# A change to a kernel

A Trainium2 kernel in raw Bass. Each change is traced through the code before it is run; then its result is given, and at the end why.

## The inputs

From the reference program:

~~~python
D_MODEL = 1024
BATCH = 1
SEQ = 256
DEPTH = 2
N_MIXERS = 2
CONV_WIDTH = 3
MLA_HEADS = 8
Q_LORA = 384
KV_LORA = 256
QK_NOPE = 128
QK_ROPE = 64
QK_HEAD = QK_NOPE + QK_ROPE
V_HEAD = 128
ROPE_THETA = 10000.0
ATTN_BLOCK = 128
PEER_HEADS = 8
PEER_KEYS = 128
PEER_EXPERTS = PEER_KEYS * PEER_KEYS
PEER_DKEY = 256
PEER_HALF = PEER_DKEY // 2
PEER_TOPK = 16
PEER_CHUNK = 128
NORM_EPS = 1e-6
kernel_name = "hybrid_shortconv_mla_peer_adaln"
_drawn_inputs = setup_inputs
def setup_inputs(seed: int = 0) -> dict:
    key = jax.random.key(seed)
    ks = jax.random.split(key, 24)
    f32 = jnp.float32
    n_conv = (DEPTH + N_MIXERS - 1) // N_MIXERS
    n_mla = DEPTH // N_MIXERS
    D = D_MODEL
    def nrm(k, shape, std):
        return jax.random.normal(k, shape, f32) * std
    def gain(k, shape):
        return 1.0 + 0.02 * jax.random.normal(k, shape, f32)
    x = jax.random.normal(ks[0], (BATCH, SEQ, D), f32)
    c = jax.random.normal(ks[1], (BATCH, D), f32)
    positions = jnp.broadcast_to(jnp.arange(SEQ, dtype=jnp.int32)[None, :], (BATCH, SEQ))
    return {
        "x": x,
        "c": c,
        "positions": positions,
        "tok_norm": gain(ks[2], (DEPTH, D)),
        "ch_norm": gain(ks[3], (DEPTH, D)),
        "ada_w": nrm(ks[4], (DEPTH, D, 6 * D), 0.5 * D ** -0.5),
        "ada_b": nrm(ks[5], (DEPTH, 6 * D), 0.02),
        "conv_in_w": nrm(ks[6], (n_conv, D, 3 * D), D ** -0.5),
        "conv_w": nrm(ks[7], (n_conv, CONV_WIDTH, D), CONV_WIDTH ** -0.5),
        "conv_out_w": nrm(ks[8], (n_conv, D, D), D ** -0.5),
        "mla_in_w": nrm(ks[9], (n_mla, D, Q_LORA + KV_LORA + QK_ROPE), D ** -0.5),
        "q_a_norm": gain(ks[10], (n_mla, Q_LORA)),
        "kv_a_norm": gain(ks[11], (n_mla, KV_LORA)),
        "q_b_w": nrm(ks[12], (n_mla, Q_LORA, MLA_HEADS * QK_HEAD), Q_LORA ** -0.5),
        "kv_b_w": nrm(ks[13], (n_mla, KV_LORA, MLA_HEADS * (QK_NOPE + V_HEAD)), KV_LORA ** -0.5),
        "q_norm": gain(ks[14], (n_mla, QK_HEAD)),
        "k_norm": gain(ks[15], (n_mla, QK_HEAD)),
        "mla_out_w": nrm(ks[16], (n_mla, MLA_HEADS * V_HEAD, D), (MLA_HEADS * V_HEAD) ** -0.5),
        "peer_q_w": nrm(ks[17], (DEPTH, D, PEER_HEADS * PEER_DKEY), D ** -0.5),
        "peer_subkeys": nrm(ks[18], (DEPTH, PEER_HEADS, 2, PEER_KEYS, PEER_HALF), PEER_HALF ** -0.5),
        "peer_u": nrm(ks[19], (DEPTH, PEER_EXPERTS, D), D ** -0.5),
        "peer_v": nrm(ks[20], (DEPTH, PEER_EXPERTS, D), 0.5),
    }
def setup_inputs(seed=0):
    import zlib
    import numpy as np
    out = dict(_drawn_inputs(seed))
    spreads = {}
    factors = {'tok_norm': 3.017,
     'ch_norm': 19.67,
     'q_a_norm': 8.0,
     'kv_a_norm': 8.0,
     'q_norm': 8.0,
     'k_norm': 8.0}
    for name, (base, spread) in spreads.items():
        noise = np.random.default_rng([zlib.crc32(name.encode()), seed]).standard_normal(out[name].shape)
        drawn = base * np.exp(spread * noise) if base else spread * noise
        out[name] = __import__('jax').numpy.asarray(drawn.astype(out[name].dtype))
    for name, factor in factors.items():
        out[name] = (out[name] * factor).astype(out[name].dtype)
    return out
~~~

## The kernel

This version passes the check below. Parts that the changes do not touch are left out, as marked.

~~~python
from contextlib import ExitStack
import numpy as np
import concourse.bass as bass
from concourse import mybir
F32 = mybir.dt.float32
F32R = mybir.dt.float32r
BF16 = mybir.dt.bfloat16
F16 = mybir.dt.float16
U32 = mybir.dt.uint32
I32 = mybir.dt.int32
ALU = mybir.AluOpType
ACT = mybir.ActivationFunctionType
AX = mybir.AxisListType
P = 128
D = 1024
KB = D // P
T = 256
TT = T // P
HEADS = 8
# ... lines 20 to 22 left out
KEYS, TOPK = 128, 16
PAIRS = 2 * HEADS
SEL = HEADS * TOPK
EPS = 1e-6
QK_HEAD = NOPE + ROPE
RAW = 4
HI, LO = 4, 2
HI_LEAD = HI - 1
ADA = 6
ADA_FIRST = 40
QUART = KEYS // 4
AHEAD = QUART
GT = 16
DUP = 4
AFTER = (1, 2, 3, 5, 6, 7)
SEARCH = [p for h in range(HEADS) for p in [("q", 2 * h), ("q", 2 * h + 1)] + ([("u", AFTER.index(h))] if h in AFTER else [])]
# ... lines 39 to 44 stand in the diff
def groups_after(j):
    n = AHEAD - EARLY - SCATTER
    return range((j - SCATTER) * FIRST // n, (j - SCATTER + 1) * FIRST // n)
QUAD = 4
CANDS = 64
# ... lines 50 to 73 left out
WIDTHS = {BASE["q_b"] + _j: 2 * Q_LORA for _j in range(6)} | {BASE["k_b"] + _j: 2 * KV_LORA for _j in range(4)}
# ... lines 75 to 83 left out
def program(nc, xT_in, c_in, pos_in, vec_in, con_in, ada_in, pan_in, key_in, iota_in, u_in, v_in, out):
    ctx = ExitStack()
    with ctx:
        def sb(name, shape, dt=F32):
            return ctx.enter_context(nc.sbuf_tensor(name, shape, dt))
        def sem(name):
            return ctx.enter_context(nc.semaphore(name))
# ... lines 91 to 95 left out
        mod = sb("mod", [P, 96])
        ada_sum = sb("ada_sum", [P, 4])
        gain = sb("gain", [P, KB])
        raw = sb("raw", [P, RAW, D])
        w_hi = sb("w_hi", [P, HI, D], F32R)
# ... lines 101 to 105 left out
        arena = sb("arena", [P, 2 * QUART * T])
# ... lines 107 to 122 left out
        act32 = ring_g[:, 0:2048]
# ... lines 124 to 157 left out
        lat = act32[:, 512:512 + 5 * T]
# ... lines 159 to 161 left out
        topv = arena[:, 0:TT * 2 * TOPK]
# ... lines 163 to 165 left out
        dec_f = [arena[:, 2048 + t * SEL * QUAD:2048 + (t + 1) * SEL * QUAD].bitcast(BF16) for t in range(TT)]
        keyx = arena[:, 12288:12288 + TT * SEL].bitcast(BF16)
        row_f = arena[:, 12544:12544 + TT * SEL]
        col_f = arena[:, 12800:12800 + TT * SEL]
# ... lines 170 to 176 stand in the diff
        best_v = arena[:, 10752:11008].rearrange("p (t n) -> p t n", t=TT)
        best_p = arena[:, 11008:11264].bitcast(U32).rearrange("p (t n) -> p t n", t=TT)
        gate = arena[:, 11264:11520].rearrange("p (t n) -> p t n", t=TT)
        dec_u = arena[:, 11520:12032].bitcast(U32).rearrange("p (x n) -> p x n", x=2)
        keys = arena[:, 8192:8192 + PAIRS * KEYS]
        yrow = arena[:, 0:TT * D]
        banks = lambda b, n: ctx.enter_context(nc.psum_tensor(f"bank{b}", [P, n * 512], F32))
# ... lines 184 to 186 left out
        PAN = ps[0:2]
# ... lines 188 to 193 left out
        BC = (SC[0], SC[1], STAT, SC[0], SC[1])
# ... lines 195 to 211 left out
        landed = [sem(f"panel_landed{i}") for i in range(RAW)]
        hi_done = sem("panel_hi_ready")
        lo_done = sem("panel_lo_ready")
        pan_done = sem("panel_multiplied")
        pair_lo_used = sem("lo_panel_of_pair_used")
        evac = {n: sem(f"evacuated_{n}") for n, _ in STAGES}
# ... lines 218 to 242 left out
        sc_done = sem("key_scores_ready")
        sc_used = sem("key_scores_used")
        gate_in = sem("gate_exponents_ready")
        gate_exp = sem("gate_exp_ready")
# ... lines 247 to 252 stand in the diff
        gate_parts = sem("gate_parts_ready")
        gates_spread = sem("gate_parts_repeated")
        gate_copied = sem("turned_gates_copied")
        hot_ready = sem("one_hots_ready")
# ... lines 257 to 259 left out
        pan_read = [sem(f"bank_read{l}") for l in range(2)]
# ... lines 261 to 306 left out
        def ring(stage, j, unroll=0, it=0):
            i = BASE[stage] + j
            step = unroll // RAW * 16
            return i % RAW, i % LO, it * step + 16 * (i // RAW + 1), it * unroll + (i + 1)
        @block.sync
        def _(sp):
            def load(src, index, stage, j, unroll=0, it=0, width=D):
                slot, _, _, n = ring(stage, j, unroll, it)
                sp.wait_ge(lo_done, n)
                sp.dma_start(raw[:, slot, 0:width], src[bass.ds(index, 1), :, 0:width].rearrange("o p n -> p (o n)")
                             ).then_inc(landed[slot], 16)
            def load_panel(stage, j, unroll=0, it=0, width=D):
                load(pan_in, it * unroll + (DENSE[stage] + j), stage, j, unroll, it, width)
            def load_ada(n, row, slot):
                sp.wait_ge(ada_used, n + 1)
                sp.dma_start(ada[:, slot, :], ada_in[bass.ds(row, 1)].rearrange("o p n -> p (o n)")
                             ).then_inc(ada_landed[slot], 16)
            def load_experts(l):
                k0 = KEYS * l
                for i, (kind, n) in enumerate(SEARCH):
                    load(*((pan_in, DENSE[f"peer_q{l}"] + n) if kind == "q" else (u_in, k0 + n)), f"sel{l}", i)
                if l == 0:
# ... lines 329 to 334 stand in the diff
                        for e in range(4):
                            v = k0 + q * QUART + e
                            load(u_in, it * 4 + (v + AHEAD), f"mix{l}", 64 * q + 2 * e, 8, it)
                            load(v_in, it * 4 + v, f"mix{l}", 64 * q + 2 * e + 1, 8, it)
                for first in (0, 4):
                    with sp.Fori(first, first + 4) as it:
                        for j in range(4):
                            load(v_in, it * 4 + (k0 + 3 * QUART + j), f"last{l}", j, 4, it)
                    if l == 0 and first == 0:
                        sp.wait_ge(g_done, 2 + 64)
                        sp.dma_start(posi, pos_in.partition_broadcast(P)).then_inc(s_pos, 16)
            sp.dma_start(crow[:], c_in.partition_broadcast(P)).then_inc(s_c, 16)
            load_ada(0, KB, 0)
            sp.dma_start(xT[:], xT_in).then_inc(s_const, 16)
            sp.dma_start(con[:, 0:C_MASK], con_in[:, 0:C_MASK]).then_inc(s_const, 16)
            sp.dma_start(vec[:], vec_in).then_inc(s_const, 16)
# ... lines 351 to 368 left out
            sp.dma_start(keys, key_in[0]).then_inc(s_key, 16)
# ... lines 370 to 381 left out
            sp.wait_ge(o_copied, HEADS)
            sp.dma_start(keys, key_in[1]).then_inc(s_key, 16)
            load_experts(1)
            for t in range(TT):
                for g in range(2):
                    sp.wait_ge(yt_added, 4 + 2 * t + g + 1)
                    part = lambda a: a.rearrange("p (k t) -> p k t", t=T)[:, 4 * g:4 * g + 4, t * P:(t + 1) * P]
                    sp.dma_start(part(out), part(xT[:])).then_inc(s_out, 16)
            sp.wait_ge(s_out, 64)
        @block.tensor
        def _(pe):
# ... lines 393 to 399 left out
            def wait_panel(stage, j, unroll=0, it=0):
                slots = wait_split(stage, j, unroll, it)
                pe.wait_ge(evac[stage], it * unroll + (j + 1))
                return slots
            def pair_hi(hi, count, slots, acts, k0, k1, wait=None):
                for p in range(2):
# ... lines 406 to 408 left out
                    for k in range(k0, k1):
                        if p == 0:
                            pe.wait_ge(hi, count + k + 1)
# ... lines 412 to 416 left out
            def pair_lo(lo, count, slots, acts):
                for p, s in enumerate(slots):
                    for k in range(KB):
                        if p == 0:
                            pe.wait_ge(lo, count + k + 1)
                        w = slice(k * P, (k + 1) * P)
                        mm = pe.matmul(PAN[p][:, 0:T], w_hi[:, s[0], w], acts[1][k], start=False, stop=(k == KB - 1))
                    mm.then_inc(pan_done, 1)
            def first_pair(hi, lo, count, wait, acts=norm_act, fill=0):
                slots = []
                for half in range(2):
                    if half:
                        busy(STAT, fill)
                    pair_hi(hi, count, slots, acts, half * KB // 2, (half + 1) * KB // 2, wait if half == 0 else None)
                pair_lo(lo, count, slots, acts)
            def conv_pair():
# ... lines 433 to 436 left out
                pe.wait_ge(lo_done, ring("conv_out", 0)[3] + RAW)
# ... lines 438 to 443 left out
                pe.wait_ge(hi_done, ring("conv_out", 1)[3])
# ... lines 445 to 453 left out
                pe.wait_ge(lo_done, ring("conv_out", 1)[3] + RAW)
# ... lines 455 to 460 left out
                for p in range(2):
# ... lines 462 to 464 left out
                    mm.then_inc(pan_done, 1)
            def full_panel(stage, j, unroll=0, it=0, acts=norm_act):
                slots = wait_panel(stage, j, unroll, it)
                product(PAN[j % 2][:, 0:T], slots, 0, KB, 0, acts).then_inc(pan_done, 1)
# ... lines 469 to 490 left out
            def busy(bank, count):
                for _ in range(count):
                    pe.matmul(bank[:], zero[:], zero[:].unsqueeze(1).broadcast_to([P, 4, P]), start=True, stop=True)
            def wait_split(stage, j, unroll, it):
                slot, lo_slot, _, n = ring(stage, j, unroll, it)
                pe.wait_ge(lo_done, n + RAW)
                return slot, lo_slot
            def wait_u(l, stage, j, unroll, it, nth):
                slots = wait_split(stage, j, unroll, it)
                pe.wait_ge(pan_read[l], nth)
# ... lines 501 to 506 stand in the diff
                pe.wait_ge(u_summed, nth)
                for k in range(KB):
                    w, a = slice(k * P, (k + 1) * P), slice(k * T, (k + 1) * T)
                    pe.matmul(bank[:, 0:2 * T], w_hi[:, slots[0], w], act_two[:, :, a], start=(k == 0), stop=False,
                              skip_group_check=True)
                    mm = pe.matmul(bank[:, 0:T], w_lo[:, slots[1], w], act_hi[:, a], start=False, stop=(k == KB - 1),
                                   skip_group_check=True)
                mm.then_inc(pan_done, 1)
            def v_products(slots, par, e, t, halves=range(2)):
                a = slice(e * T + t * P, e * T + (t + 1) * P)
                for wt, parts in ((wt_hi, (0, 1)), (wt_lo, (0,))):
                    for v in parts:
                        for n in halves:
                            mm = pe.matmul(YB[2 * t + n][:], wt[:, par, a], (w_hi, w_lo)[v][:, slots[v], n * 512:(n + 1) * 512],
                                           start=False, stop=False, skip_group_check=True)
                return mm
            def v_panel(stage, j, unroll, it, par, e):
                slots = wait_split(stage, j, unroll, it)
                for t in range(TT):
                    mm = v_products(slots, par, e, t)
                mm.then_inc(pan_done, 1)
            def scatter_side(l, par, count):
                pe.wait_ge(hot_ready, count)
                pe.wait_ge(g_read, count + 1)
# ... lines 531 to 537 left out
            def scatter(l, par, count):
                pe.wait_ge(hot_ready, count)
                pe.wait_ge(g_read, count)
# ... lines 541 to 547 left out
            def peer(l):
# ... lines 549 to 554 left out
                def scores(i, h, p):
                    pe.wait_ge(pan_read[l], i + 3)
# ... lines 557 to 561 left out
                for i, (kind, n) in enumerate(SEARCH):
                    if i == 0:
                        first_pair(norm_hi, norm_ready, KB * (2 * l + 1), lambda p: wait_u(l, f"sel{l}", p, 0, 0, p + 1))
                    if i > 1:
                        u_panel(l, f"sel{l}", i, 0, 0, i + 1, PAN[i % 2])
                    if i and SEARCH[i - 1][0] == "q":
                        scores(i - 1, *divmod(SEARCH[i - 1][1], 2))
                def turn(t):
                    pe.wait_ge(dec_done, TT * l + t + 1)
                    for x in range(2):
                        chosen = eq[t].rearrange("p (n j) -> p n j", j=TOPK)[:, x * SEL:(x + 1) * SEL]
                        for j in range(TOPK):
                            pe.matmul(GB[t][:, x * P:(x + 1) * P], chosen[:, :, j], ident_b[:],
                                      start=(j == 0), stop=(j == TOPK - 1))
                    mm = pe.transpose(GB[t][:, 2 * P:3 * P], gate[:, t, :], ident)
                    mm.then_inc(idx_done, 1)
# ... lines 578 to 584 stand in the diff
                    pe.matmul(YB[n][:], zero[:], act_hi[:, 0:512], start=True, stop=False, skip_group_check=True)
                for q in range(3):
                    with pe.Fori(0, 8) as it:
                        for s in range(2):
                            j = 64 * q + 4 * s
                            wide_u_panel(l, f"mix{l}", j, 8, it, it * 4 + (96 * l + 32 * q + 2 * s + 1), PAN[0])
                            pe.wait_ge(wt_ready, it * 2 + (64 * l + 16 * q + s + 1))
                            v_panel(f"mix{l}", j + 1, 8, it, s, 0)
                            wide_u_panel(l, f"mix{l}", j + 2, 8, it, it * 4 + (96 * l + 32 * q + 2 * s + 2), PAN[1])
                            scatter_side(l, s, it * 2 + (64 * l + 16 * (q + 1) + s + 1))
                            v_panel(f"mix{l}", j + 3, 8, it, s, 1)
# ... lines 596 to 622 left out
                for e in range(2):
                    v_products(slots[e], 1, e, 1, (1,)).then_inc(pan_done, 1)
# ... lines 625 to 640 left out
            def attention():
# ... lines 642 to 646 left out
                def in_panel(j, bank):
                    product(bank[:, 0:T], wait_split("mla_in", j, 0, 0), 0, KB, 0).then_inc(pan_done, 1)
# ... lines 649 to 656 left out
                def head_panel(stage, j, bank, width, kb, acts):
                    slots = wait_split(stage, j, 0, 0)
                    product(bank[:, 0:T], slots, 0, kb, 0, acts)
                    product(bank[:, T:2 * T], slots, width, kb, 0, acts).then_inc(pan_done, 1)
# ... lines 661 to 663 left out
                for k in range(KVB):
                    pe.wait_ge(lo_done, ring("v_b", k)[3] + RAW)
# ... lines 666 to 673 left out
                    mm.then_inc(pan_done, 1)
# ... lines 675 to 699 left out
                def spread_key_rstd(n):
                    bank = BC[n]
# ... lines 702 to 780 left out
            pe.sem_inc(pan_done, HI)
            pe.sem_inc(g_done, 2)
            pe.wait_ge(s_eps, 1)
            pe.sem_inc(u_summed, 2)
            busy(PAN[0], 28)
# ... lines 786 to 788 left out
            busy(PAN[0], 50)
# ... lines 790 to 792 left out
            conv_pair()
            for j in range(2, 8):
                full_panel("conv_out", j, acts=conv_act)
            peer(0)
            attention()
            peer(1)
        @block.scalar
        def _(act):
            def split_hi(stage, j, unroll=0, it=0):
                slot, _, count, n = ring(stage, j, unroll, it)
                width = D if unroll else WIDTHS.get(BASE[stage] + j, D)
                act.wait_ge(landed[slot], count)
                act.wait_ge(pan_done, n)
                nc.scalar.copy(w_hi[:, slot, 0:width], raw[:, slot, 0:width]).then_inc(hi_done, 1)
            def split_act(n, c0, width):
                act.wait_ge(f32_ready, n)
                nc.scalar.copy(act_hi[:, c0:c0 + width], lat[:, c0:c0 + width]).then_inc(act_hi_ready, 1)
            def warm(func):
                nc.scalar.activation(warm_to[:], eps[:], func)
            def squares(t, half=None):
                by_block = lambda a, w: a.rearrange("p (k t) -> p k t", t=w)
                k = slice(0, KB) if half is None else slice(half * KB // 2, (half + 1) * KB // 2)
                nc.scalar.activation(by_block(sq[:, t * D:(t + 1) * D], P)[:, k], by_block(xT[:], T)[:, k, t * P:(t + 1) * P],
                                     ACT.Square).then_inc(sq_ready, 1)
            def rms_of(n):
                act.wait_ge(sum_ready, n)
                nc.scalar.activation(rms[:, 0:TT], STAT[:, 0:TT], ACT.Sqrt, bias=eps[:], scale=1.0 / D
                                     ).then_inc(rms_ready, 1)
            def normalise(n, l, s0):
                for k in range(KB):
                    act.wait_ge(scaled, KB * (n - 1) + k + 1)
                    c = l * 48 + s0 * KB + k
                    nc.scalar.activation(act_hi[:, k * T:(k + 1) * T], act32[:, k * T:(k + 1) * T],
                                         ACT.Identity, bias=mod[:, c:c + 1]).then_inc(norm_hi, 1)
            def conv_high(k):
# ... lines 828 to 830 left out
                nc.scalar.copy(conv_act[0][k], conv_ps[k]).then_inc(conv_hi, 1)
# ... lines 832 to 838 left out
            def gelu(l, stage, j, unroll, it, bank, slot):
                act.wait_ge(pan_done, ring(stage, j, unroll, it)[3] + HI)
                nc.scalar.activation(ring_g[:, bass.ds(slot * T, T)], bank[:, 0:T], ACT.Gelu).then_inc(pan_read[l], 1)
            def copy_low(l, stage, j, unroll, it, bank, slot):
                act.wait_ge(pan_done, ring(stage, j, unroll, it)[3] + HI)
                nc.scalar.copy(ring_g[:, bass.ds(slot * T, T)], bank[:, T:2 * T]).then_inc(lo_copied, 1)
            def gelu_sum(slot):
                g = ring_g[:, bass.ds(slot * T, T)]
                nc.scalar.activation(g, g, ACT.Gelu).then_inc(u_gelu, 1)
            def copy_gates(quarter, par, count, token0):
                act.wait_ge(g_done, count + 2)
                g = arena[:, quarter % 2 * QUART * T:(quarter % 2 + 1) * QUART * T].rearrange("p (a t) -> p a t", t=T)
                nc.scalar.copy(g[:, :, bass.ds(token0, GT)], GB[par][:].rearrange("p (t a) -> p a t", a=QUART)
                               ).then_inc(g_read, 1)
            def copy_first(quarter, count, token0):
                act.wait_ge(g_done, count + 2)
                g = arena[:, quarter % 2 * QUART * T:(quarter % 2 + 1) * QUART * T].rearrange("p (a t) -> p a t", t=T)
                for n in range(2):
                    i = nc.scalar.copy(g[:, :, bass.ds(token0 + n * (GT // 2), GT // 2)],
                                       GB[n][:].rearrange("p (t x a) -> p x a t", x=2, a=QUART)[:, 0])
                i.then_inc(g_first, 1)
            def split_weighted(par, count):
                act.wait_ge(w_mul, count)
                nc.scalar.copy(wt_hi[:, par, :], w32[:]).then_inc(wt_hi_ready, 1)
            def peer(l):
# ... lines 864 to 869 stand in the diff
                    if kind == "q":
                        act.wait_ge(pan_done, ring(f"sel{l}", i)[3] + HI)
                        nc.scalar.copy(q_sb[:, n % 2, :], PAN[i % 2][:, 0:T]).then_inc(pan_read[l], 1)
                    else:
                        gelu(l, f"sel{l}", i, 0, 0, PAN[i % 2], n)
                def turned(t):
# ... lines 876 to 878 left out
                    for n, to in enumerate((ia_t, ib_t)):
                        i = nc.scalar.copy(to[:, t * P * DUP:(t + 1) * P * DUP].rearrange("p (t r) -> p t r", r=DUP),
                                           GB[t][:, n * P:(n + 1) * P].unsqueeze(2).broadcast_to([P, P, DUP]))
                    i.then_inc(idx_copied, 1)
                    if t == TT - 1:
                        act.wait_ge(gate_parts, l + 1)
                        for part, to in ((g_high, gh_t), (g_low, gl_t)):
                            i = nc.scalar.copy(to[:].rearrange("p (t r) -> p t r", r=DUP),
                                               part.unsqueeze(2).broadcast_to([P, T, DUP]))
                        i.then_inc(gates_spread, 1)
# ... lines 889 to 895 stand in the diff
                        nc.scalar.copy(keyx, top_i.rearrange("p t n -> p (t n)")).then_inc(keys_cast, 1)
                        nc.scalar.activation(gate, gate, ACT.Exp).then_inc(gate_exp, 1)
                        warm(ACT.Gelu)
                    if j == EXP_AFTER + 3:
                        act.wait_ge(ranks_ready, l + 1)
                        for x, f in enumerate((row_f, col_f)):
                            i = nc.scalar.copy(rank_places(1, x), f[:, SEL:2 * SEL].unsqueeze(2).broadcast_to([P, SEL, QUAD]))
# ... lines 903 to 906 left out
                def split_part(part, ready, count, done):
                    act.wait_ge(ready, count)
                    nc.scalar.copy(part(wt_hi[:, 0, :]), part(w32[:])).then_inc(done, 1)
                def mix_body(q, it, end):
                        for s in range(2):
                            j = 64 * q + 4 * s
                            split_hi(f"mix{l}", j + HI_LEAD, 8, it)
# ... lines 914 to 955 left out
            act.sem_inc(g_read, 2)
# ... lines 957 to 966 left out
            nc.scalar.copy(rstd[:, T:2 * T], STAT[:, T:2 * T]).then_inc(rstd0_copied, 1)
# ... lines 968 to 970 left out
            for k in range(KB):
                act.wait_ge(by_rstd, 1 + k * 2 // KB)
                c = slice(k * T, (k + 1) * T)
                nc.scalar.activation(act32[:, c], act32[:, c], ACT.Copy, scale=gain[:, k:k + 1]).then_inc(by_gain, 1)
# ... lines 975 to 983 left out
            act.wait_ge(pan_done, ring("conv_in", 23)[3] + HI)
# ... lines 985 to 990 left out
            def root(sums, col, width, dims, done):
                nc.scalar.activation(rms[:, col:col + width], sums, ACT.Sqrt, bias=eps[:], scale=1.0 / dims).then_inc(done, 1)
# ... lines 993 to 996 left out
            def copy_keys(j):
                act.wait_ge(pan_done, ring("k_b", j)[3] + HI)
                c = slice(j * 2 * T, (j + 1) * 2 * T)
                nc.scalar.copy(kn[:, c], PAN[j % 2][:]).then_inc(evac["k_b"], 1)
# ... lines 1001 to 1008 left out
            act.wait_ge(pan_done, ring("mla_in", 3)[3] + HI)
# ... lines 1010 to 1014 left out
            for k in range(KVB):
                act.wait_ge(f32_ready, k + 1)
                nc.scalar.copy(kv_act[0][k], SC[k][:, 0:T]).then_inc(act_hi_ready, 1)
# ... lines 1018 to 1030 left out
            for k, count in ((0, 2), (2, 2), (1, 3)):
                act.wait_ge(f32_ready, KVB + count)
                nc.scalar.copy(norm_act[0][k], q_lat[k]).then_inc(act_hi_ready, 1)
# ... lines 1034 to 1039 left out
            for x in range(2):
                act.wait_ge(pan_done, ring("q_b", x)[3] + HI)
# ... lines 1042 to 1070 left out
            for i in range(HEADS + 3):
                if 2 <= i <= HEADS + 1:
                    act.wait_ge(p_tr, i - 1)
                    nc.scalar.copy(pT[:, i % 2, :], TR[i % 2][:, 0:384]).then_inc(p_copied, 1)
                if i < HEADS:
                    act.wait_ge(s_masked, i + 1)
                    for t, (c0, c1) in enumerate(((0, P), (P, 3 * P))):
                        e = nc.scalar.activation(s_sb[:, i % 3, c0:c1], s_sb[:, i % 3, c0:c1], ACT.Exp,
                                                 bias=smax[:, i % 3, t:t + 1], scale=rstd[:, 24 + 8 * t + i:25 + 8 * t + i],
                                                 accum_out=ssum[:, i % 3, t:t + 1])
                    e.then_inc(p_exp, 1)
                if i >= 3:
                    h = i - 3
                    act.wait_ge(o_done, h + 1)
                    nc.scalar.copy(act_hi[:, h * T:(h + 1) * T], (OV, STAT)[h % 2][:, 0:T]).then_inc(o_hi, 1)
# ... lines 1086 to 1088 left out
        def _(pool):
            def split_lo(stage, j, unroll=0, it=0):
                slot, lo_slot, _, n = ring(stage, j, unroll, it)
                width = D if unroll else WIDTHS.get(BASE[stage] + j, D)
                pool.wait_ge(hi_done, n)
                if stage in PAIRS_IN_ORDER and LO <= j < 2 * LO:
                    pool.wait_ge(pair_lo_used, LO * PAIRS_IN_ORDER.index(stage) + j - LO + 1)
                else:
                    pool.wait_ge(pan_done, n + HI - LO)
                pool.tensor_tensor(w_lo[:, lo_slot, 0:width], raw[:, slot, 0:width],
                                   w_hi[:, slot, 0:width].bitcast(F32), ALU.subtract).then_inc(lo_done, 1)
# ... lines 1100 to 1111 left out
            for j in range(24):
                split_lo("conv_in", j)
            for j in range(KB):
                split_lo("conv_out", j)
            select_panels(0)
            with pool.Fori(0, 96 - ADA_FIRST) as it:
                pool.wait_ge(ada1_used, it + 1)
                pool.sem_inc(ada_seen, 1)
                pool.dma_start(ada1[:], ada_in[bass.ds(it + ADA_FIRST, 1)].rearrange("o p n -> p (o n)")
                               ).then_inc(ada1_landed, 16)
            pool.wait_ge(lo_done, ring("last0", 31)[3] + RAW)
            for j in range(7):
                split_lo("mla_in", j)
            for stage, count in (("v_b", 2), ("k_b", 4), ("q_b", 6)):
                for j in range(count):
                    split_lo(stage, j)
            for j in range(KB):
                split_lo("mla_out", j)
            select_panels(1)
        @block.vector
        def _(dve):
            def split_lo(stage, j, unroll=0, it=0):
                slot, lo_slot, _, n = ring(stage, j, unroll, it)
                width = D if unroll else WIDTHS.get(BASE[stage] + j, D)
                dve.wait_ge(hi_done, n)
                dve.wait_ge(pan_done, n + HI - LO)
                dve.tensor_tensor(w_lo[:, lo_slot, 0:width], raw[:, slot, 0:width], w_hi[:, slot, 0:width].bitcast(F32),
                                  ALU.subtract).then_inc(lo_done, 1)
            def wait_product(stage, j, unroll=0, it=0):
                dve.wait_ge(pan_done, ring(stage, j, unroll, it)[3] + HI)
            def mod_col(l, s):
                return l * 48 + s * KB
            def modulation(col, n, sums=ada_sum):
                dve.drain()
                dve.tensor_tensor(mod[:, bass.ds(col, n)], sums[:, 0:n], vec[:, bass.ds(col + V_ADAB, n)], ALU.add)
                dve.drain()
            def ada_row(row, step, it, j):
                slot = row % ADA
                dve.wait_ge(ada_landed[slot], it * (step // ADA * 16) + 16 * (row // ADA + 1))
                dve.tensor_tensor_reduce(out=ada[:, slot, :], in0=ada[:, slot, :], in1=silu_c, scale=1.0,
# ... lines 1152 to 1160 left out
            def gains(l, g0, s0):
                sc = mod_col(l, s0 + 1)
                dve.scalar_tensor_tensor(out=gain[:], in0=mod[:, sc:sc + KB], scalar=1.0, in1=vec[:, g0:g0 + KB],
                                         op0=ALU.add, op1=ALU.mult)
                dve.drain()
            def scale_x(n):
                dve.wait_ge(rstd_spread, n)
                for k in range(KB):
                    c = slice(k * T, (k + 1) * T)
                    dve.scalar_tensor_tensor(out=act32[:, c], in0=xT[:, c], scalar=gain[:, k:k + 1], in1=STAT[:, T:2 * T],
                                             op0=ALU.mult, op1=ALU.mult).then_inc(scaled, 1)
            def normalised_lo(n, l, s0):
                sh = mod_col(l, s0)
                for k in range(KB):
                    dve.wait_ge(norm_hi, KB * (n - 1) + k + 1)
                    c = slice(k * T, (k + 1) * T)
# ... lines 1177 to 1182 stand in the diff
                    xk = xT[:, j * T:(j + 1) * T]
                    dve.scalar_tensor_tensor(out=xk, in0=PAN[j % 2][:, 0:T], scalar=mod[:, mod_col(l, 2) + j:mod_col(l, 2) + j + 1],
                                             in1=xk, op0=ALU.mult, op1=ALU.add).then_inc(evac[stage], 1)
                    if j == 1 and between is not None:
# ... lines 1187 to 1197 left out
                dve.sem_inc(x_ready, 1)
            def best_first(sets, release=0):
                for src, vals, _, _ in sets:
# ... lines 1201 to 1216 left out
            def select(l):
# ... lines 1218 to 1224 left out
                def pairs(h):
                    return [(cands[:, t, :], best_v[:, t, h * TOPK:(h + 1) * TOPK],
                             best_p[:, t, h * TOPK:(h + 1) * TOPK], cwork[:, t * CANDS:(t + 1) * CANDS]) for t in tiles]
                def add_halves():
                    for c0, i0, rows, width in CAND_ROWS:
                        dve.tensor_tensor(cands[:, :, c0:c0 + rows * width].rearrange("p t (i j) -> p t i j", j=width),
                                          tops[:, :, 0, i0:i0 + rows].unsqueeze(3).broadcast_to([P, TT, rows, width]),
                                          tops[:, :, 1, 0:width].unsqueeze(2).broadcast_to([P, TT, rows, width]), ALU.add)
# ... lines 1233 to 1238 left out
                    add_halves()
                best_first(pairs(HEADS - 1))
                best_second(pairs(HEADS - 1))
                hk = lambda a: a.rearrange("p t (h k) -> p (t h) k", k=TOPK)
# ... lines 1243 to 1249 stand in the diff
                    dve.wait_ge(s_iota, 32)
                    dve.tensor_copy(ident_b[:], ident)
                    dve.tensor_copy(iota[:], iota_w.rearrange("p (b r) -> p b r", r=GT)[:, :, 0])
                    dve.drain()
# ... lines 1254 to 1259 left out
                dve.wait_ge(lo_done, ring(f"ahead{l}", POOL_AHEAD - 1)[3] + RAW)
# ... lines 1261 to 1274 left out
                dve.tensor_tensor(col_f, rank, col_f, ALU.subtract).then_inc(ranks_ready, 1)
# ... lines 1276 to 1286 left out
                for t in tiles:
# ... lines 1288 to 1301 left out
                    dve.sem_inc(dec_done, 1)
# ... lines 1303 to 1307 left out
                dve.tensor_tensor(g_low, g32_t[:], g_high, ALU.subtract).then_inc(gate_parts, 1)
# ... lines 1309 to 1314 left out
            def second_key_hots(par, count, token0):
                dve.wait_ge(g_done, count)
# ... lines 1317 to 1325 left out
            def add_gates(quarter, nth, token0):
                dve.wait_ge(g_first, nth)
# ... lines 1328 to 1333 left out
            def sum_products(nth, bank, slot):
                dve.wait_ge(lo_copied, nth)
                g = ring_g[:, bass.ds(slot * T, T)]
                dve.tensor_tensor(g, bank[:, 0:T], g, ALU.add).then_inc(u_summed, 1)
            def weigh(slot, key, count, gelus=0):
                dve.drain()
                dve.wait_ge(g_read, count)
# ... lines 1341 to 1348 left out
            def split_part(part, hi_done_of_part, count):
                dve.wait_ge(hi_done_of_part, count)
                return dve.tensor_tensor(part(wt_lo[:, 0, :]), part(w32[:]), part(wt_hi[:, 0, :]).bitcast(F32), ALU.subtract)
            def split_weighted(par, count):
                dve.wait_ge(wt_hi_ready, count)
# ... lines 1354 to 1369 left out
            def experts(l):
                for j in range(SCATTER, AHEAD - EARLY):
                    for g in groups_after(j):
                        second_key_hots(g % 2, 64 * l + g + 1, g * GT)
# ... lines 1374 to 1380 stand in the diff
                    for s in range(2):
                        j = 64 * q + 4 * s
                        token0 = (it * 2 + s) * GT
                        split_lo(f"mix{l}", j + 1, 8, it)
                        second_key_hots(s, it * 2 + (64 * l + 16 * (q + 1) + s + 1), token0)
                        split_lo(f"mix{l}", j + 2, 8, it)
                        sum_products(it * 4 + (96 * l + 32 * q + 2 * s + 1), PAN[0], it * 4 + 2 * s)
# ... lines 1388 to 1390 left out
                        split_lo(f"mix{l}", j + 3, 8, it)
# ... lines 1392 to 1397 left out
                        split_lo(f"mix{l}", j + 4, 8, it)
# ... lines 1399 to 1445 left out
                dve.sem_inc(x_ready, 1)
# ... lines 1447 to 1465 left out
            def attention():
                dve.sem_inc(evac["mla_in"], 2)
# ... lines 1468 to 1470 left out
                def copy_latent(j, k):
                    wait_product("mla_in", j)
                    dve.tensor_copy(lat[:, k * T:(k + 1) * T], PAN[j % 2][:, 0:T]).then_inc(evac["mla_in"], 1)
# ... lines 1474 to 1479 left out
                def latent_lo(n, to, x, hi):
                    dve.wait_ge(act_hi_ready, n)
                    dve.tensor_tensor(to, x, hi.bitcast(F32), ALU.subtract).then_inc(act_ready, 1)
# ... lines 1483 to 1485 left out
                dve.sem_inc(lat_in, 1)
# ... lines 1487 to 1504 left out
                dve.sem_inc(lat_in, 1)
# ... lines 1506 to 1509 left out
                for n, bank in enumerate(VB):
# ... lines 1511 to 1514 left out
                    dve.tensor_copy(vv[:, n * 512:(n + 1) * 512], bank[:]).then_inc(v_copied, 1)
# ... lines 1516 to 1556 left out
                dve.sem_inc(evac["mla_out"], 2)
# ... lines 1558 to 1562 left out
                def output_lo(h):
                    dve.wait_ge(o_hi, h + 1)
                    c = slice(h * T, (h + 1) * T)
                    dve.tensor_tensor(act_lo[:, c], (OV, STAT)[h % 2][:, 0:T], act_hi[:, c].bitcast(F32),
                                      ALU.subtract).then_inc(o_copied, 1)
# ... lines 1568 to 1599 left out
            dve.sem_inc(lo_done, RAW)
            dve.sem_inc(ada_used, ADA)
            dve.sem_inc(ada1_used, 1)
            dve.sem_inc(sc_used, 2)
            dve.sem_inc(evac["conv_in"], 2)
# ... lines 1605 to 1618 left out
            for half in range(2):
# ... lines 1620 to 1622 left out
                dve.sem_inc(scaled, 4)
# ... lines 1624 to 1628 left out
            for it in range(2):
                for b in range(4):
# ... lines 1631 to 1633 left out
                    dve.tensor_copy(c_sb, PAN[3 * b % 2][:, 0:T]).then_inc(evac["conv_in"], 1)
# ... lines 1635 to 1656 left out
                    dve.sem_inc(conv_gated, 1)
                    if end:
                        dve.sem_inc(evac["conv_out"], 2)
# ... lines 1660 to 1690 left out
def kernel(x, c, positions, tok_norm, ch_norm, ada_w, ada_b, conv_in_w, conv_w, conv_out_w,
# ... lines 1692 to 1697 left out
    def panels(w):
        k, n = w.shape[0] // P, w.shape[1] // P
        return w.reshape(k, P, n, P).transpose(2, 1, 0, 3).reshape(n, P, k * P)
    def packed(p, per):
        n, _, w = p.shape
# ... lines 1703 to 1748 left out
~~~

## The check

Each version is built for the chip and then run in the instruction-level simulator with its race detector on. The run must end, and the outputs must be finite and agree with the reference within bounds. A version can fail by a data race, a semaphore race, a deadlock, NaN or inf, wrong values, a read of memory that it has not written, or a refusal by the build. The simulator fills memory that was never written with NaN and refuses most reads of bytes that still belong to an earlier tile.

## Change 1, to the kernel above

~~~diff
--- before.py
+++ after.py
@@ -39,6 +39,7 @@
 EARLY = len(AFTER)
 POOL_AHEAD = 6
 EXP_AFTER = 5
+WHOLE = (10, 17)
 TURN = (11, 13)
 SCATTER = 14
 FIRST = KEYS // 8
@@ -170,7 +171,8 @@
         from_f = arena[:, 13056:13056 + TT * SEL]
         rank_places = lambda t, x: dec_f[t][:, x * SEL * QUAD:(x + 1) * SEL * QUAD].rearrange("p (n r) -> p n r", r=QUAD)
         iota_w = arena[:, 5120:5120 + KEYS * GT // 2].bitcast(BF16)
-        eq = [arena[:, a:a + SEL * TOPK].bitcast(BF16) for a in (13312, 3584)]
+        eq = [arena[:, a:a + SEL * TOPK].bitcast(BF16) for a in (0, 3584)]
+        act_f32 = arena[:, 13312:13312 + KB * T]
         g_high, g_low = [arena[:, a:a + T // 2].bitcast(F16) for a in (6144, 6144 + T // 2)]
         esum = arena[:, 6656:6656 + 16]
         top_i = arena[:, 10240:10752].bitcast(U32).rearrange("p (t n) -> p t n", t=TT)
@@ -247,6 +249,7 @@
         dec_done = sem("chosen_experts_decoded")
         idx_done = sem("chosen_experts_turned")
         idx_copied = sem("chosen_experts_repeated")
+        act_kept = sem("peer_input_kept_whole")
         keys_cast = sem("key_numbers_cast")
         ranks_ready = sem("rows_and_columns_ready")
         ranks_cast = sem("rows_and_columns_of_tile1_cast")
@@ -329,6 +332,8 @@
                     sp.dma_start(con[:, C_MASK:C_N], con_in[:, C_MASK:C_N]).then_inc(s_iota, 16)
                     sp.dma_start(iota_w, iota_in).then_inc(s_iota, 16)
                 for j in range(AHEAD - EARLY):
+                    if j - RAW in WHOLE:
+                        sp.wait_ge(pan_done, ring(f"ahead{l}", j - RAW)[3] + HI)
                     load(u_in, k0 + EARLY + j, f"ahead{l}", j)
                 for q in range(3):
                     with sp.Fori(0, 8) as it:
@@ -501,6 +506,15 @@
                 return slots
             def u_panel(l, stage, j, unroll, it, nth, bank):
                 product(bank[:, 0:T], wait_u(l, stage, j, unroll, it, nth), 0, KB, 0).then_inc(pan_done, 1)
+            def whole_u_panel(l, stage, j, nth, bank):
+                slot, _, count, _ = ring(stage, j)
+                pe.wait_ge(landed[slot], count)
+                pe.wait_ge(act_kept, l + 1)
+                pe.wait_ge(pan_read[l], nth)
+                for k in range(KB):
+                    mm = pe.matmul(bank[:, 0:T], raw[:, slot, k * P:(k + 1) * P], act_f32[:, k * T:(k + 1) * T], start=(k == 0),
+                                   stop=(k == KB - 1))
+                mm.then_inc(pan_done, 1)
             def wide_u_panel(l, stage, j, unroll, it, nth, bank):
                 slots = wait_split(stage, j, unroll, it)
                 pe.wait_ge(pan_read[l], 2 + AHEAD + 16)
@@ -578,7 +592,10 @@
                 for j in range(AHEAD - EARLY):
                     if j in TURN:
                         turn(TURN.index(j))
-                    u_panel(l, f"ahead{l}", j, 0, 0, len(SEARCH) + 1 + j, PAN[j % 2])
+                    if j in WHOLE:
+                        whole_u_panel(l, f"ahead{l}", j, len(SEARCH) + 1 + j, PAN[j % 2])
+                    else:
+                        u_panel(l, f"ahead{l}", j, 0, 0, len(SEARCH) + 1 + j, PAN[j % 2])
                     for g in groups_after(j) if j >= SCATTER else ():
                         scatter(l, g % 2, 64 * l + g + 1)
                 for n in range(4):
@@ -864,6 +881,11 @@
                 rms_of(2 * l + 2)
                 act.sem_inc(pan_read[l], 2)
                 normalise(2 * l + 2, l, 3)
+                for k in range(KB):
+                    c = slice(k * T, (k + 1) * T)
+                    i = nc.scalar.activation(act_f32[:, c], act32[:, c], ACT.Identity,
+                                             bias=mod[:, l * 48 + 3 * KB + k:l * 48 + 3 * KB + k + 1])
+                i.then_inc(act_kept, 1)
                 warm(ACT.Gelu)
                 for i, (kind, n) in enumerate(SEARCH):
                     split_hi(f"sel{l}", i + HI_LEAD)
@@ -889,7 +911,10 @@
                 for j in range(AHEAD - EARLY):
                     if j in TURN:
                         turned(TURN.index(j))
-                    split_hi(f"ahead{l}", j + HI_LEAD)
+                    if j + HI_LEAD in WHOLE:
+                        act.sem_inc(hi_done, 1)
+                    else:
+                        split_hi(f"ahead{l}", j + HI_LEAD)
                     gelu(l, f"ahead{l}", j, 0, 0, PAN[j % 2], EARLY + j)
                     if j == EXP_AFTER:
                         act.wait_ge(gate_in, l + 1)
@@ -1177,6 +1202,11 @@
                     dve.scalar_tensor_tensor(out=act_lo[:, c], in0=act32[:, c], scalar=mod[:, sh + k:sh + k + 1],
                                              in1=act_hi[:, c].bitcast(F32), op0=ALU.add, op1=ALU.subtract
                                              ).then_inc(norm_ready, 1)
+            def split_ahead(l, j):
+                if j in WHOLE:
+                    dve.sem_inc(lo_done, 1)
+                else:
+                    split_lo(*((f"ahead{l}", j) if j < AHEAD - EARLY else (f"mix{l}", 0)))
             def add_to_x(stage, l, last_count, between=None):
                 for j in range(KB):
                     wait_product(stage, j)
@@ -1243,7 +1273,7 @@
                 bv = hk(best_v)
                 lows = iter(range(POOL_AHEAD, SCATTER + 1))
                 def next_lo():
-                    split_lo(f"ahead{l}", next(lows))
+                    split_ahead(l, next(lows))
                 dve.tensor_tensor(hk(gate), bv, bv[:, :, 0:1].broadcast_to([P, TT * HEADS, TOPK]), ALU.subtract
                                   ).then_inc(gate_in, 1)
                 if l == 0:
@@ -1374,7 +1404,7 @@
                         if g == 0:
                             dve.wait_ge(gates_spread, l + 1)
                         first_key_hots(0, g % 2, g * GT)
-                    split_lo(*((f"ahead{l}", j + 1) if j + 1 < AHEAD - EARLY else (f"mix{l}", 0)))
+                    split_ahead(l, j + 1)
                 weigh(0, 0, 64 * l + 16 + 2)
                 split_weighted(0, 64 * l + 1)
                 def mix_body(q, it, end):
~~~

### Trace

1. The hunks in order.
 - `WHOLE = (10, 17)` names two panels of the `ahead` stage.
 - `eq[0]` moves from arena word 13312 to 0; `act_f32` takes 13312 on, `KB * T` words.
 - New semaphore `act_kept`.
 - SP: before loads 14 and 21, a wait on `pan_done` of panels 10 and 17.
 - PE: `whole_u_panel` multiplies `raw` (F32) by `act_f32` into `PAN[j % 2]`.
 - PE loop: panels 10 and 17 go through it.
 - ACT: eight `Identity` activations into `act_f32`, the last incrementing `act_kept`.
 - ACT: `sem_inc(hi_done, 1)` replaces `split_hi` of panels 10 and 17.
 - DVE: `split_ahead` gives `sem_inc(lo_done, 1)` for the two panels; its two callers change.

2. Space. `arena` has 2·32·256 = 16384 words. `act_f32` is 13312..15360, inside it, and `from_f` ends at 13056 + 256 = 13312. `eq[0]` is 128·16 = 2048 words, 0..2048, and `dec_f[0]` begins at 2048. No new SBUF tensor is made. The two ranges touch their neighbours without overlap.

3. Who else uses 0..2048 while `eq[0]` lives? `topv` takes 0..64, read in the selection by DVE; lines 163-165 are left out, so other tenants cannot be listed. `eq[0]` is written in the decode loop ending in `dec_done`, after `best_second(pairs(HEADS - 1))`, so the `tops` reads printed in `add_halves` lie earlier on DVE's FIFO. Afterwards `copy_gates` for quarter 0 writes 0..8192. It waits `g_done, count + 2`, which a scatter raises at panel `j >= 14`; `turn(0)`, the reader of `eq[0]`, is issued at j = 11. The Trainium skill states that matmuls complete in program order, so the read precedes the overwrite. `eq[1]`, at 3584, lies under the same quarter.

4. Who overwrites `act_f32` before panel 17 has read it? Quarter 1 takes 8192..16384 and covers it. `copy_first` for quarter 1 follows `scatter_side` in the mix loop (`q + 1` with q = 0), issued on PE after the whole `ahead` loop. `copy_gates` writes the even quarter in `ahead`. `keys` is 8192..10240. No printed name between the norm and panel 17 touches 13312..15360 now that `eq[0]` is gone.

5. Who writes `act_f32`, and from what? ACT computes `act32 + mod` with the same column `l * 48 + 3 * KB + k` as `normalise(2 * l + 2, l, 3)`. `act32` is `ring_g[:, 0:2048]`; `normalise` has waited `scaled` through all eight blocks, so the input is present. The first `gelu` into `ring_g` is later on ACT and waits `pan_done` of a product that needs a `split_hi` copy issued on ACT after these reads, so it cannot come before they complete. `act_kept` comes once per layer on the last of eight in-order activations; PE waits `l + 1`. In layer 1 earlier users of the region, such as attention, finish before x is complete and rescaled. The operand holds the unsplit norm value.

6. Is the matmul legal? `raw` and `act_f32` are both F32 in SBUF, 128 × 128 and 128 × 256, output 1 KiB within one bank. `start=(k == 0)`, `stop` on the last. Bank reuse waits `pan_read[l]` with the same `nth` as `u_panel`. All operands are finite and the values match the high-low product closely.

7. Panel 10's data slot. Panel 10 is loaded under `lo_done` for its slot's previous owner, panel 6. PE waits `landed[slot]` at panel 10's count. The next load into the slot is panel 14, and SP first waits `pan_done, ring(...)[3] + HI`, n of panel 10 plus 4, matching the initial `pe.sem_inc(pan_done, HI)`. That closes the overwrite that the early `lo_done` would have allowed. The same holds for 17 and 21, so no later `landed` increment precedes PE's wait.

8. Counts. `hi_done` and `lo_done` gain one for each whole panel, so panel 11 still sees its own n. `lows` runs 6..14, covering 10; `split_ahead(l, j + 1)` in `experts` starts at 15 and covers 17. At j + 1 = 26 it falls to `mix` 0, as before. ACT's skip occurs at j = 7 and j = 14.

9. Deadlock? Load 14 waits for PE panel 10, which needs `landed`, `act_kept`, and `gelu` of panel 8. Loads 11 to 13 are issued ahead of it. ACT needs panel 14 at j = 11, where `split_hi` already waits `pan_done` of panel 10. DVE's `split_lo` of 12 waits `pan_done` of 10, which no longer needs DVE's split of 10. Load 21 has the same shape. No cycle appears.

10. Can a bare `sem_inc` overtake the split ahead of it? On ACT, `split_hi` of panel 9 and `gelu` of panel 6 precede the increment at j = 7. Were it to fire while copy 9 is in flight, DVE's wait for panel 9 could pass early. The Trainium skill warns that a sequencer-only increment may fire before prior engine work completes. The `gelu` in between is queued behind the copy, and its sequencer wait comes after that copy was issued; neither proves the copy's completion. On DVE, `split_lo` of 16 is followed by the hot writes of groups 2 and 3, with `g_done` waits, before the increment for 17. Between lows 9 and 10 other selection work may stand, in left-out lines. Whether `sem_inc` lowers to such an instruction, or is held in order on its engine, is not printed. `dve.sem_inc(dec_done, 1)` and `dve.sem_inc(x_ready, 1)` signal completed writes, but lines just above them are left out. This remains the one exposed place; the printed lines do not show that it fails.

11. Weighing. Memory lifetimes, counts and slot reuse close on printed lines. The riskiest new access is PE's direct read of `raw`, closed by `pe.wait_ge(landed[slot], count)` and SP's wait on `pan_done` before loads 14 and 21. The remaining doubt is the ordering of the bare increments, which would show as a race. The likelier forecast is a pass.

Verdict before the run: it passes the check (chance of passing: 66 in 100).

### Result

The version failed with a semaphore race.

~~~text
SemaphoreRace: DVE (I-12204) waits for semaphore $110 panel_hi_ready >= 63, which can be met by Activation (I-9023) (incremented it to 63) and also by Activation (I-9035) (incremented it to 65): on hardware the wait may pass after either.
~~~

## Trying a fix

Step 10 found it. Counting 32 convolution and 22 `sel0` panels, likely the whole ring before `ahead0`, 63 is panel 8's copy and 65 panel 10's bare `act.sem_inc(hi_done, 1)`. Each bare increment, DVE's `lo_done` twin included, must follow its predecessors' completion; a wait on its own semaphore supplies that.

~~~diff
--- before.py
+++ after.py
@@ -913,4 +913,5 @@
                         turned(TURN.index(j))
                     if j + HI_LEAD in WHOLE:
+                        act.wait_ge(hi_done, ring(f"ahead{l}", j + HI_LEAD)[3] - 1)
                         act.sem_inc(hi_done, 1)
                     else:
@@ -1205,4 +1206,5 @@
             def split_ahead(l, j):
                 if j in WHOLE:
+                    dve.wait_ge(lo_done, ring(f"ahead{l}", j)[3] + RAW - 1)
                     dve.sem_inc(lo_done, 1)
                 else:
~~~

Both bare increments now follow every increment that an earlier wait counted, so `hi_done` 65 cannot satisfy the wait for 63, nor can `lo_done` run ahead. The counts do not change. Each new wait needs only splits already issued, with `RAW` covering the initial `lo_done` increments, so no cycle appears. The remaining risk is a second fault hidden by this one, chiefly an unprinted tenant of the moved arena ranges. Chance of passing: 77 in 100.

The patched version passed the check.

The run confirms that the reported race is gone and the checked outputs agree; the patched version was not run on a chip. The patch cures the fault: each bare increment now follows completion of its predecessor's split. No run tested the `lo_done` wait alone. The cause's base for `ahead0` rests on left-out lines, as its "likely" says.

## Why change 1 failed

For a wait for at least a count, a later increment is safe when it is ordered after that wait or after the increments that the wait counted. The Trainium skill's PSUM page gives the reason for doubt here: sem ops run on the sequencer, which waits only for dispatch, so an increment by itself signals completion only when attached to the engine instruction or to a drain; a bare one needs before it a wait that proves the completion, or an explicit drain.

Before the change each `hi_done` count of the stage came from `.then_inc(hi_done, 1)` on its copy, and ACT's queue is in order. By that page a chip could be harmed: DVE could subtract a `w_hi` not yet written from `raw`. Not run there.

The trace in hindsight. Step 10 reached the exact place and described the right event, that the increment could fire with copy 9 in flight, then left it open. It said "Whether `sem_inc` lowers to such an instruction, or is held in order on its engine, is not printed". The skill's PSUM page names sem ops as sequencer-only, so the increment needed a proof of completion, and the step itself found none: "neither proves the copy's completion".

The test was to read the waits just before the increment at j = 7. `gelu` of panel 6 waits only for panel 6's product, and `split_hi` of panel 9 only for panel 5's and for load 9. Neither depends on copies 8 or 9. Nor do the waits at j = 5, after copy 8 is issued: `gelu` of panel 5 waits for that panel's product, and `gate_in` comes from a subtraction that DVE issues before its own splits begin. The reach is also wider than step 10 said, since copy 8 is exposed too.

Step 8 counted totals only; it did not ask which increment could meet each wait. Step 11 then weighed an open ordering hole as a pass. The counts in steps 7 to 9 hold, and the patched version keeps them.

To carry over. When a change replaces an increment attached to an engine instruction by a bare `sem_inc` on a counting semaphore, check, for each wait that it could help to meet and that does not count it, that it is ordered after that wait or after the increments that the wait counts. If neither holds for a wait that does not count it, and all the increments are of 1, the bare count can stand in for theirs.
